# A change to a kernel

A Trainium2 kernel in Tile. Each change is traced through the code before it is run; then its result is given, and at the end why.

## The inputs

From the reference program:

~~~python
D_MODEL = 1024
BATCH = 1
SEQ = 512
DEPTH = 1
GM_GROUPS = 4
GM_DIM = 128
GM_WIDTH = GM_GROUPS * GM_DIM
GM_CHUNK = 128
GDN_HEADS = 4
GDN_DK = 128
GDN_DV = 128
GDN_QK_WIDTH = GDN_HEADS * GDN_DK
GDN_V_WIDTH = GDN_HEADS * GDN_DV
GDN_CONV = 4
GDN_CHUNK = 64
D_MIX = GM_WIDTH + GDN_V_WIDTH
IN_SPLITS = (GM_WIDTH, 2 * GM_WIDTH, 2 * GM_WIDTH + GDN_QK_WIDTH, 2 * GM_WIDTH + 2 * GDN_QK_WIDTH, 2 * GM_WIDTH + 2 * GDN_QK_WIDTH + GDN_V_WIDTH, 2 * GM_WIDTH + 2 * GDN_QK_WIDTH + 2 * GDN_V_WIDTH, 2 * GM_WIDTH + 2 * GDN_QK_WIDTH + 2 * GDN_V_WIDTH + GDN_HEADS)
IN_COLS = IN_SPLITS[-1] + GDN_HEADS
N_EXPERTS = 32
TOP_K = 4
D_FF = D_MODEL
SWIGLU_LIMIT = 7.0
SWIGLU_ALPHA = 1.702
MOE_BLOCK = 256
N_MOD = 6
EPS = 1e-6
kernel_name = 'hybrid_gmlp_gdn_moe_adaln'
_drawn_inputs = setup_inputs
def setup_inputs(seed: int = 0) -> dict:
    key = jax.random.key(seed)
    ks = jax.random.split(key, 24)
    L, D = DEPTH, D_MODEL
    def nrm(k, shape, s):
        return s * jax.random.normal(k, shape, jnp.float32)
    return {
        'x': nrm(ks[0], (BATCH, SEQ, D), 1.0),
        'c': nrm(ks[1], (BATCH, D), 1.0),
        'w_ada': nrm(ks[2], (L, D, N_MOD * D), 0.5 * D ** -0.5),
        'b_ada': nrm(ks[3], (L, N_MOD * D), 0.02),
        'norm1_w': 1.0 + nrm(ks[4], (L, D), 0.05),
        'w_in': nrm(ks[5], (L, D, IN_COLS), D ** -0.5),
        'gm_vnorm_w': 1.0 + nrm(ks[6], (L, GM_GROUPS, GM_DIM), 0.05),
        'gm_w_spatial': nrm(ks[7], (L, GM_GROUPS, GM_CHUNK, GM_CHUNK), GM_CHUNK ** -0.5),
        'gm_b_spatial': 1.0 + nrm(ks[8], (L, GM_GROUPS, GM_CHUNK), 0.1),
        'gdn_conv_w': nrm(ks[9], (L, GDN_CONV, 2 * GDN_QK_WIDTH + GDN_V_WIDTH), GDN_CONV ** -0.5),
        'gdn_a_log': jnp.log(jax.random.uniform(ks[10], (L, GDN_HEADS), jnp.float32, 1.0, 16.0)),
        'gdn_dt_bias': jnp.log(jnp.expm1(jax.random.uniform(ks[11], (L, GDN_HEADS), jnp.float32, 1e-3, 1e-1))),
        'gdn_onorm_w': 1.0 + nrm(ks[12], (L, GDN_DV), 0.05),
        'w_out': nrm(ks[13], (L, D_MIX, D), D_MIX ** -0.5),
        'norm2_w': 1.0 + nrm(ks[14], (L, D), 0.05),
        'w_router': nrm(ks[15], (L, D, N_EXPERTS), D ** -0.5),
        'b_router': nrm(ks[16], (L, N_EXPERTS), 0.01),
        'w_gu': nrm(ks[17], (L, N_EXPERTS, D, 2 * D_FF), D ** -0.5),
        'b_gu': nrm(ks[18], (L, N_EXPERTS, 2 * D_FF), 0.02),
        'w_down': nrm(ks[19], (L, N_EXPERTS, D_FF, D), D_FF ** -0.5),
        'b_down': nrm(ks[20], (L, N_EXPERTS, D), 0.02),
        'norm_f_w': 1.0 + nrm(ks[21], (D,), 0.05),
    }
def setup_inputs(seed=0):
    import zlib
    import numpy as np
    out = dict(_drawn_inputs(seed))
    spreads = {}
    factors = {'norm1_w': 2.702,
     'gm_vnorm_w': 6.891,
     'gm_b_spatial': 2.859,
     'gdn_dt_bias': 3.218,
     'gdn_onorm_w': 5.553,
     'b_router': 36.959,
     'b_gu': 47.136,
     'b_down': 56.497,
     'norm2_w': 6.921}
    for name, (base, spread) in spreads.items():
        noise = np.random.default_rng([zlib.crc32(name.encode()), seed]).standard_normal(out[name].shape)
        drawn = base * np.exp(spread * noise) if base else spread * noise
        out[name] = jnp.asarray(drawn.astype(out[name].dtype))
    for name, factor in factors.items():
        out[name] = (out[name] * factor).astype(out[name].dtype)
    return out
~~~

## The kernel

This version passes the check below. Parts that the changes do not touch are left out, as marked.

~~~python
from contextlib import ExitStack
import concourse.bass as bass
import concourse.tile as tile
from concourse import mybir
F32 = mybir.dt.float32
F32R = mybir.dt.float32r
BF16 = mybir.dt.bfloat16
I32 = mybir.dt.int32
U32 = mybir.dt.uint32
AF = mybir.ActivationFunctionType
OP = mybir.AluOpType
AX = mybir.AxisListType
PSUM = bass.MemoryType.PSUM
DRAM = bass.MemoryType.DRAM
P = 128
SEQ = 512
D = 1024
KC = D // P
NT = SEQ // P
NE = 32
TOPK = 4
EPS = 1e-6
NEG = -1e30
COL_U, COL_GV, COL_Q, COL_K, COL_V, COL_Z, COL_AB = 0, 512, 1024, 1536, 2048, 2560, 3072
N_CHUNK = 8
CH = 64
# ... lines 27 to 32 stand in the diff
def row_bcast(src, offset, n, parts=P):
    return bass.AP(tensor=src.tensor, offset=src.offset + offset, ap=[[0, parts], [1, n]])
def hybrid_block(tc, x, c, w_ada, b_ada, norm1_w, w_in, gm_vnorm_w, gm_w_spatial, gm_b_spatial,
                 gdn_conv_w, gdn_a_log, gdn_dt_bias, gdn_onorm_w, w_out, norm2_w, w_router,
                 b_router, w_gu, b_gu, w_down, b_down, norm_f_w, out, dbg=None, n_exp=NE):
    nc = tc.nc
    V, S, G, T = nc.vector, nc.scalar, nc.gpsimd, nc.tensor
    top = ExitStack()
    const = top.enter_context(tc.tile_pool(name="const", bufs=1, side="left"))
    r0 = top.enter_context(tc.tile_pool(name="r0", bufs=1, side="left"))
    ry = ExitStack()
    yp = ry.enter_context(tc.tile_pool(name="yp", bufs=1, side="right"))
    pps = ExitStack()
    psB = pps.enter_context(tc.tile_pool(name="psB", bufs=8, space=PSUM))
# ... lines 47 to 49 left out
    def mm(o, l, r, start=True, stop=True):
        T.matmul(o, l, r, start=start, stop=stop, skip_group_check=True)
    def bank(shape=None):
        return psB.tile(shape or [P, 512], F32, name="bank", tag="bank")
    def rsqrt(dst, src, pool):
        shp = [P, src.free_size()]
        a = pool.tile(shp, F32, name=f"rs{shp[1]}", bufs=2)
        y = pool.tile(shp, F32, name=f"ry{shp[1]}", bufs=2)
        V.tensor_scalar(a.bitcast(I32), src.bitcast(I32), 1, None, op0=OP.logical_shift_right)
        V.tensor_scalar(y.bitcast(I32), a.bitcast(I32), -1.0, 1597463007.0, op0=OP.mult, op1=OP.add)
        for i in range(3):
            V.scalar_tensor_tensor(a, y, -0.5, y, op0=OP.mult, op1=OP.mult)
            V.tensor_tensor(a, a, src, op=OP.mult)
            V.scalar_tensor_tensor(dst if i == 2 else y, a, 1.5, y, op0=OP.add, op1=OP.mult)
    pro = ExitStack()
    pp = pro.enter_context(tc.tile_pool(name="pro", bufs=1, side="right", reuse_waits="tile"))
    pre = ExitStack()
    pq = pre.enter_context(tc.tile_pool(name="pre", bufs=1, side="right"))
# ... lines 68 to 79 left out
    def load_ada1(half):
        for k in range(KC):
            w = pq.tile([P, 2, 512], F32, name="ada1", bufs=12)
            nc.sync.dma_start(w, w_ada[0, k * P:(k + 1) * P, 0:2048].rearrange(
                "p (s h c) -> p s h c", s=2, h=2)[:, :, half, :])
            ada1[half, k] = w
    load_ada1(0)
    jp = pp.tile([P, P], I32, name="jp")
    G.iota(jp, pattern=[[1, P]], base=0, channel_multiplier=-1)
    ident = const.tile([P, P], F32, name="ident")
    V.tensor_scalar(ident, jp, 0.0, None, op0=OP.is_equal)
    ones = pp.tile([P, P], F32, name="ones")
    V.memset(ones, 1.0)
    one_col = ones[:, 0:1]
    cols_ps = bank([P, 125])
    T.transpose(cols_ps, vt, ident[0:125, 0:125])
    cols = const.tile([P, 125], F32, name="cols")
    V.tensor_copy(cols, cols_ps)
    c_act = const.tile([P, KC], F32, name="c_act")
    S.activation(c_act, cols[:, 0:8], AF.Silu)
    n1c, n2c, onc, bac = cols[:, 8:16], cols[:, 16:24], cols[:, 72:73], cols[:, 73:121]
    def convc(j, blk):
# ... lines 102 to 114 stand in the diff
    def w_cols(c0):
        return w_in[0, :, c0:c0 + 256]
# ... lines 117 to 124 stand in the diff
    n_used = [0]
    def ahead(n):
        while len(ready) < min(n_used[0] + n, len(order)):
            src, i = order[len(ready)]
            f = len(ready) - n_in
            g1f = (f // 2) % 2
            ready.append(load_half(src, i, g1row[:, None, g1f * 512:(g1f + 1) * 512].to_broadcast([P, 2, 512])
                                   if f >= 0 else None))
    def take():
        ahead(3)
        n_used[0] += 1
        return ready[n_used[0] - 1]
    def proj_half(ps, w, i, j):
        hi, lo = w
        js = slice(j * P, (j + 1) * P)
        n = 0
        for a, b in ((hi, hhi), (lo, hhi), (hi, hlo)):
            for k in range(4):
                mm(ps, a[:, k, js], b[:, i * 4 + k, :], start=i == 0 and n == 0, stop=i == 1 and n == 11)
                n += 1
    hT = r0.tile([P, KC, SEQ], F32, name="hT", tag="f16")
# ... lines 146 to 148 left out
        S.activation(sq, xts[t], AF.Square, accum_out=ss[:, t:t + 1])
    V.tensor_scalar(ss, ss, 1.0 / D, EPS, op0=OP.mult, op1=OP.add)
    rsqrt(ss, ss, pq)
    for t in range(NT):
        V.tensor_scalar(xts[t], xts[t], ss[:, t:t + 1], None, op0=OP.mult)
    for kk in range(2):
        for t in range(NT):
            ps = bank([P, 4, P])
            for j in range(4):
                k = kk * 4 + j
                T.transpose(ps[:, j, :], xts[t][:, k * P:(k + 1) * P], ident)
            S.activation(hT[:, kk * 4:kk * 4 + 4, t * P:(t + 1) * P], ps, AF.Copy)
    sel2 = const.tile([P, 2], F32, name="sel2")
    V.tensor_tensor(sel2[:, 0:1], ident[:, 0:1], ident[:, 32:33], op=OP.add)
    V.tensor_tensor(sel2[:, 1:2], ident[:, 64:65], ident[:, 96:97], op=OP.add)
    g1row = pp.tile([P, D], F32, name="g1row")
# ... lines 165 to 167 left out
    hhi = yp.tile([P, KC, SEQ], F32R, name="hhi", tag="hi16")
    hlo = yp.tile([P, KC, SEQ], F32R, name="hlo", tag="lo16")
    def modulate(half):
        mrow = bank()
        for k in range(KC):
            for s_ in range(2):
                g = s_ * 2 + k % 2
                mm(mrow[g * 32:g * 32 + 32, :], c_act[:, k:k + 1].to_broadcast([P, 32]),
                   ada1[half, k][:, s_, :], start=k < 2, stop=k >= KC - 2)
        mrs = pq.tile([P, 512], F32, name="mrs")
        V.tensor_copy(mrs, mrow)
        mc = bank([P, 4, 2])
        for j in range(4):
            mm(mc[:, j, :], mrs[:, j * P:(j + 1) * P], sel2)
        ks = slice(half * 4, half * 4 + 4)
        V.tensor_tensor(sh1[:, ks], mc[:, :, 0], bac[:, half * 4:half * 4 + 4], op=OP.add)
        V.tensor_tensor(s1[:, ks], mc[:, :, 1], bac[:, 8 + half * 4:12 + half * 4], op=OP.add)
        V.scalar_tensor_tensor(s1[:, ks], s1[:, ks], 1.0, n1c[:, ks], op0=OP.add, op1=OP.mult)
        for k in range(half * 4, half * 4 + 4):
            V.tensor_scalar(hT[:, k, :], hT[:, k, :], s1[:, k:k + 1], sh1[:, k:k + 1],
                            op0=OP.mult, op1=OP.add)
            S.activation(hhi[:, k, :], hT[:, k, :], AF.Copy)
            V.tensor_tensor(hlo[:, k, :], hT[:, k, :], hhi[:, k, :].bitcast(F32), op=OP.subtract)
# ... lines 191 to 193 left out
    fps = [bank() for _ in range(6)]
    for f in range(3):
        w = take()
# ... lines 197 to 201 left out
    pre.close()
    gds = ExitStack()
    gd = gds.enter_context(tc.tile_pool(name="gd", bufs=1, side="right", reuse_waits="tile"))
    ivs = ExitStack()
    iv = ivs.enter_context(tc.tile_pool(name="iv", bufs=1, side="right", reuse_waits="tile"))
    jp64 = gd.tile([P, CH], I32, name="jp64")
    V.tensor_copy(jp64[0:64, :], jp[0:64, 0:64])
    V.tensor_copy(jp64[64:128, :], jp[64:128, 64:128])
    tri64 = gd.tile([P, CH], F32, name="tri64")
    V.tensor_scalar(tri64, jp64, 0.0, None, op0=OP.is_ge)
    strict64 = gd.tile([P, CH], F32, name="strict64")
    V.tensor_scalar(strict64, jp64, 0.0, None, op0=OP.is_gt)
    id64 = gd.tile([P, CH], F32, name="id64")
    V.tensor_scalar(id64, jp64, 0.0, None, op0=OP.is_equal)
    mneg = gd.tile([P, CH], BF16, name="mneg")
    V.tensor_scalar(mneg, jp64, 0.0, NEG, op0=OP.is_lt, op1=OP.mult)
    ident_b = gd.tile([P, P], BF16, name="ident_b")
    V.tensor_copy(ident_b, ident)
# ... lines 220 to 224 left out
    V.scalar_tensor_tensor(tribd, jp, 0.0, bd1, op0=OP.is_ge, op1=OP.mult)
    ii = gd.tile([P, 32], I32, name="ii")
    G.iota(ii, pattern=[[1, 32]], base=0, channel_multiplier=0)
    pi = gd.tile([P, 32], I32, name="pi")
    G.iota(pi, pattern=[[0, 32]], base=0, channel_multiplier=1)
    id32 = gd.tile([P, 32], F32, name="id32")
    lvl = gd.tile([P, 5, 32], F32, name="lvl")
# ... lines 232 to 243 left out
    V.tensor_scalar(lvl, lvl, 0.0, None, op0=OP.max)
# ... lines 245 to 250 left out
        t = gd.tile([P, SEQ], F32, name="cv", tag="cv", bufs=3)
        S.activation(t, ps, AF.Copy, scale=convc(3, blk))
# ... lines 253 to 257 left out
    def bc_col(a, n):
        return a[:, :, None].to_broadcast([P, a.shape[1], n])
# ... lines 260 to 280 left out
        G.iota(si, pattern=[[1, 2], [4, 2], [2, 2]], base=0, channel_multiplier=0)
        sp = gd.tile([16, 8], I32, name="sp")
        G.iota(sp, pattern=[[0, 8]], base=0, channel_multiplier=1)
        V.tensor_scalar(sp, sp, 7, None, op0=OP.bitwise_and)
# ... lines 285 to 295 left out
        for ch in range(N_CHUNK):
# ... lines 297 to 306 left out
        V.tensor_scalar(tmp(2), tmp(1), 2.0, None, op0=OP.add)
        V.reciprocal(tmp(3), tmp(2))
        V.tensor_tensor(tmp(4), tmp(1), tmp(3), op=OP.mult)
        V.tensor_tensor(tmp(5), tmp(4), tmp(4), op=OP.mult)
# ... lines 311 to 313 left out
        V.scalar_tensor_tensor(tmp(6), tmp(6), 1.0, tmp(4), op0=OP.add, op1=OP.mult)
        V.tensor_scalar(ga, ga, 0.0, None, op0=OP.max)
        V.scalar_tensor_tensor(ga, tmp(6), 2.0, ga, op0=OP.mult, op1=OP.add)
# ... lines 317 to 320 left out
        S.activation(tmp(7), beta, AF.Exp, scale=-1.0)
        V.tensor_scalar(tmp(7), tmp(7), 1.0, None, op0=OP.add)
# ... lines 323 to 341 left out
    V.tensor_scalar(trif, jp, 0.0, None, op0=OP.is_ge)
    bsp = gd.tile([P, 4, P], F32, name="bsp")
# ... lines 344 to 349 left out
    def ada_rest():
        free = [0, 1, 2, 3]
        steps = [(part, k) for part in range(2, 6) for k in range(KC)]
# ... lines 353 to 359 left out
        for part in range(2, 6):
# ... lines 361 to 400 left out
            if part == 2:
                for half in range(2):
                    fs = slice(half * 512, (half + 1) * 512)
                    ps = bank()
                    mm(ps, ones, acc[:, fs])
                    V.tensor_tensor(g1row[:, fs], g1row[:, fs], ps, op=OP.add)
            elif part == 5:
                for half in range(2):
                    fs = slice(half * 512, (half + 1) * 512)
                    ps = bank()
                    mm(ps, ones, acc[:, fs])
                    V.tensor_tensor(g2f[:, fs], g2f[:, fs], ps, op=OP.add)
            else:
                ps = bank([P, KC])
                for i in range(KC):
                    mm(ps[:, i:i + 1], acc[:, i * P:(i + 1) * P], one_col)
                dst = sh2 if part == 3 else s2
                V.tensor_tensor(dst, ps, bac[:, part * 8:part * 8 + 8], op=OP.add)
                if part == 4:
                    V.scalar_tensor_tensor(s2, s2, 1.0, n2c, op0=OP.add, op1=OP.mult)
            free.append(ab_)
            yield
    background = ada_rest()
    def rep(m, n):
        return m[:, None, :].to_broadcast([P, n, m.shape[1]])
    kT = gd.tile([P, N_CHUNK, 2, 2, CH], F32, name="kT", tag="kz")
    qT = gd.tile([P, N_CHUNK, 2, 2, CH], F32, name="qT")
    vT = gd.tile([P, N_CHUNK, 2, 2, CH], F32, name="vT", tag="vo")
    def proj(use):
        ps = [bank() for _ in range(2)]
        for i in range(2):
            w = take()
            for j in range(2):
                proj_half(ps[j], w, i, j)
                if i:
                    late.append(lambda j=j: use(j, ps[j]))
                yield
    def conv_to(dst, hp, base):
        return lambda hb, ps: conv_silu(ps, base + hp * 2 + hb, dst[:, :, hp, hb, :])
    def first_fill():
        yield from proj(conv_to(qT, 1, 0))
        for hp in range(2):
            yield from proj(conv_to(vT, hp, 8))
    fill_from = [first_fill()]
    late = []
    n_back = 2
    def fill(n):
        for i in range(n):
            if fill_from:
                done = late[:]
                late.clear()
                if next(fill_from[0], fill_from) is fill_from:
                    fill_from.pop(0)
                for f in done:
                    f()
            for _ in range(n_back):
                next(background, None)
# ... lines 458 to 461 left out
    for f in range(3):
        w = take()
        for hb in range(2):
            proj_half(fps[f * 2 + hb], w, 1, hb)
            for g in late:
                g()
            late.clear()
            use = conv_to(*((kT, f, 4) if f < 2 else (qT, 0, 0)))
            late.append(lambda use=use, hb=hb, ps=fps[f * 2 + hb]: use(hb, ps))
# ... lines 471 to 474 left out
    fill(1)
    pw = bank([P, 4, P])
    for g in range(4):
        T.transpose(pw[:, g, :], wsl[:, g, :], ident)
    V.tensor_tensor(wsT, pw, rep(trif, 4), op=OP.mult)
    NC2 = N_CHUNK * 2
    gcf, egf = gcol.rearrange("p c h -> p (c h)"), eg.rearrange("p c h -> p (c h)")
    bef = beta.rearrange("p c h -> p (c h)")
    gt = iv.tile([P, NC2, CH], F32, name="gt", tag="gt")
    dec = gd.tile([P, NC2, CH], F32, name="dec")
    decs = iv.tile([P, NC2, CH], F32, name="decs", tag="xf")
    V.tensor_tensor(gt, bc_col(gaf, CH), rep(tri64, NC2), op=OP.mult)
    for g in range(2):
        gs = slice(g * 8, g * 8 + 8)
        gr = bank([P, 8, CH])
        mm(gr, ident_b, rep(mneg, 8), start=True, stop=False)
        mm(gr, bd1, gt[:, gs, :], start=False, stop=True)
        V.tensor_tensor(dec[:, gs, :], gr, bc_col(gcf[:, gs], CH), op=OP.subtract)
        S.activation(dec[:, gs, :], dec[:, gs, :], AF.Exp)
        G.tensor_tensor(decs[:, gs, :], dec[:, gs, :], rep(strict64, 8), op=OP.mult)
    ssk = gd.tile([P, 2, NC2], F32, name="ssk")
    nrm = gd.tile([P, 7, NC2], F32, name="nrm")
    rk, rq, rki, b2, brk, kd, bkd = (nrm[:, i, :] for i in range(7))
    mt = iv.tile([P, NC2, CH], F32, name="mt", tag="mt")
    scr = iv.tile([P, NC2, CH], F32, name="scr", tag="gt")
    for g in range(2):
        gs = slice(g * 8, g * 8 + 8)
        kk = bank([P, 8, CH])
        for c8 in range(8):
            ch, hp = divmod(g * 8 + c8, 2)
            for hb in range(2):
                mm(kk[hb * 64:hb * 64 + 64, c8, :], kT[:, ch, hp, hb, :], kT[:, ch, hp, hb, :])
        V.tensor_tensor(scr[:, gs, :], kk, rep(id64, 8), op=OP.mult)
        V.tensor_tensor(mt[:, gs, :], kk, decs[:, gs, :], op=OP.mult)
    V.tensor_reduce(ssk[:, 0, :], scr, axis=AX.X, op=OP.add)
    V.tensor_scalar(ssk[:, 0, :], ssk[:, 0, :], EPS, None, op0=OP.add)
    fill(1)
    rsqrt(rk, ssk[:, 0, :], gd)
    V.tensor_tensor(brk, bef, rk, op=OP.mult)
    V.tensor_tensor(b2, brk, rk, op=OP.mult)
    V.tensor_tensor(mt, mt, bc_col(b2, CH), op=OP.mult)
    V.tensor_tensor(rki, ssk[:, 0, :], rk, op=OP.mult)
    V.tensor_tensor(kd, edf, rk, op=OP.mult)
    V.tensor_tensor(bkd, brk, kd, op=OP.mult)
    fill(1)
    md = iv.tile([P, NC2, 32], F32, name="md")
# ... lines 521 to 533 stand in the diff
    for gs in halves:
        turn(gs)
    fill(1)
    for n in range(4):
        p1s = []
        for gs in halves:
            p1 = bank([P, 8, 32])
            p1s.append(p1)
# ... lines 542 to 548 stand in the diff
        p2s = []
        for gs in halves:
            p2 = bank([P, 8, 32])
            p2s.append(p2)
            for c8 in range(8):
                for q in range(4):
                    r = slice(q * 32, q * 32 + 32)
                    mm(p2[r, c8, :], w1[r, gs.start + c8, :], xtd[r, gs.start + c8, :])
        for gs, p2 in zip(halves, p2s):
            V.tensor_tensor(xtd[:, gs, :], xtd[:, gs, :], p2, op=OP.subtract)
            turn(gs)
        fill(1)
    q_lo = [slice(hb * 64, hb * 64 + 32) for hb in range(2)]
    q_hi = [slice(hb * 64 + 32, hb * 64 + 64) for hb in range(2)]
    p1 = bank([P, NC2, 32])
    for cc in range(NC2):
        for a, b in zip(q_lo, q_hi):
            mm(p1[b, cc, :], mt[a, cc, 32:64], xd[a, cc, :])
    for b in q_hi:
        S.activation(w1[b], p1[b], AF.Copy)
    fill(1)
    p2 = bank([P, NC2, 32])
    for cc in range(NC2):
        for a, b in zip(q_lo, q_hi):
            mm(p2[a, cc, :], w1[b, cc, :], xtd[b, cc, :])
    xf = iv.tile([P, NC2, CH], F32, name="xf", tag="xf")
    for b in q_hi:
        V.memset(xf[b, :, 0:32], 0.0)
    for a, b in zip(q_lo, q_hi):
        G.tensor_copy(xf[a, :, 0:32], xtd[a])
        G.tensor_copy(xf[b, :, 32:64], xtd[b])
        V.tensor_scalar(xf[a, :, 32:64], p2[a], -1.0, None, op0=OP.mult)
    xfe = iv.tile([P, NC2, CH], F32, name="xfe", tag="gt")
    xfv = gd.tile([P, NC2, CH], F32, name="xfv")
    V.tensor_tensor(xfe, xf, bc_col(egf, CH), op=OP.mult)
    V.tensor_tensor(xfv, xf, bc_col(rki, CH), op=OP.mult)
    while fill_from:
        fill(1)
    qkt = gd.tile([P, NC2, CH], F32, name="qkt")
    scr = iv.tile([P, NC2, CH], F32, name="scr2", tag="mt")
    for g in range(4):
        gs = slice(g * 4, g * 4 + 4)
        kk = bank([P, 4, 2, CH])
        for c4 in range(4):
            ch, hp = divmod(g * 4 + c4, 2)
            for hb in range(2):
                r = slice(hb * 64, hb * 64 + 64)
                mm(kk[r, c4, 0], qT[:, ch, hp, hb, :], qT[:, ch, hp, hb, :])
                mm(kk[r, c4, 1], kT[:, ch, hp, hb, :], qT[:, ch, hp, hb, :])
        V.tensor_tensor(scr[:, gs, :], kk[:, :, 0, :], rep(id64, 4), op=OP.mult)
        V.tensor_tensor(qkt[:, gs, :], kk[:, :, 1, :], dec[:, gs, :], op=OP.mult)
    V.tensor_reduce(ssk[:, 1, :], scr, axis=AX.X, op=OP.add)
    V.tensor_scalar(ssk[:, 1, :], ssk[:, 1, :], EPS, None, op0=OP.add)
    rsqrt(rq, ssk[:, 1, :], gd)
    G.tensor_tensor(qkt, qkt, bc_col(rk, CH), op=OP.mult)
    ktk = gd.tile([P, NC2, P], F32, name="ktk")
    vtk = gd.tile([P, NC2, P], F32, name="vtk")
    for src, dst in ((kT, ktk), (vT, vtk)):
        for g in range(4):
            pk = bank([P, 4, P])
            for c4 in range(4):
                ch, hp = divmod(g * 4 + c4, 2)
                T.transpose(pk[:, c4, :], src[:, ch, hp].rearrange("p b i -> p (b i)"), ident)
            S.activation(dst[:, g * 4:g * 4 + 4, :], pk, AF.Copy)
    nz = gd.tile([P, 2, NC2, CH], F32, name="nz", tag="kz")
    for g in range(2):
        for hb in range(2):
            r = slice(hb * 64, hb * 64 + 64)
            pz = bank([P, 8, CH])
            for c8 in range(8):
                mm(pz[:, c8, :], ktk[r, g * 8 + c8, :], xfe[r, g * 8 + c8, :])
            S.activation(nz[:, hb, g * 8:g * 8 + 8, :], pz, AF.Copy, scale=-1.0)
    ivs.close()
    xp = top.enter_context(tc.tile_pool(name="xp", bufs=1, side="left", reuse_waits="tile"))
# ... lines 623 to 627 left out
    V.tensor_copy(sel_i, ident[0:96, 0:96])
# ... lines 629 to 631 left out
    def bias_parts():
        for q in range(6):
            src = b_down[0, :, (q - 4) * 512:(q - 3) * 512] if q > 3 else b_gu[0, :, q * 512:(q + 1) * 512]
            bf = gd.tile([96, 512], F32, name="bf", tag="cv", bufs=3)
# ... lines 636 to 638 left out
            yield
            V.tensor_copy(bo, bf)
            V.tensor_tensor(bf[0:64], bf[0:64], bo[0:64], op=OP.subtract)
            V.tensor_copy(bo[0:64], bf[0:64])
            yield
            V.tensor_tensor(bf[0:32], bf[0:32], bo[0:32], op=OP.subtract)
            V.tensor_copy(bo[0:32], bf[0:32])
            yield
    for _ in background:
        pass
    yy = r0.tile([P, KC, SEQ], F32, name="yy", tag="f16")
    ya, yb = yy[:, 0:4], yy[:, 4:8]
    yhi = yp.tile([P, KC, SEQ], F32R, name="yhi", tag="hi16")
    ylo = yp.tile([P, KC, SEQ], F32R, name="ylo", tag="lo16")
# ... lines 653 to 660 stand in the diff
        pgs = [bank([P, 2, 256]) for _ in range(2)]
        for i in range(2):
            hi, lo = take()
            for t in range(NT):
                n = 0
                for a, b in ((hhi, hi), (hhi, lo), (hlo, hi)):
                    for k in range(4):
                        mm(pgs[t // 2][:, t % 2, :], a[:, i * 4 + k, t * P:(t + 1) * P], b[:, k, :],
                           start=i == 0 and n == 0 and t % 2 == 0, stop=i == 1 and n == 11)
                        n += 1
                if t % 2:
                    yield
        def norm():
            for tp in range(2):
                gv = gd.tile([P, 2, 2, P], F32, name="gv", bufs=2)
                S.activation(gv.rearrange("p t a b -> p t (a b)"), pgs[tp], AF.Gelu)
                gsq = gd.tile([P, 4, P], F32, name="gsq")
                gss = gd.tile([P, 4], F32, name="gss", bufs=2)
                gvf = gv.rearrange("p t a b -> p (t a) b")
                V.tensor_tensor(gsq, gvf, gvf, op=OP.mult)
                V.tensor_reduce(gss, gsq, axis=AX.X, op=OP.add)
                V.tensor_scalar(gss, gss, 1.0 / P, EPS, op0=OP.mult, op1=OP.add)
                rsqrt(gss, gss, gd)
                V.tensor_tensor(gvf, gvf, bc_col(gss, P), op=OP.mult)
                then.append((half, tp * 2 * P, gv))
        late.append(norm)
    def gate_mix(half, t0, gv):
        pz = bank([P, 2, 2, P])
# ... lines 689 to 701 stand in the diff
        n = 0
        for i, (hi, lo) in enumerate(w):
            for a, b in ((yhi, hi), (ylo, hi), (yhi, lo)):
                for k in range(2):
                    mm(ps, a[:, part * 4 + i * 2 + k, ts], b[:, k, :], start=n == 0, stop=n == 11)
                    n += 1
# ... lines 708 to 732 stand in the diff
                late.append(out_mm(0, w, f, t))
                yield
    fill_from.append(second_fill())
    background = bias_parts()
    n_back = 1
    st = gd.tile([P, 2, 2, P], F32, name="st")
    oo = gd.tile([P, NC2, P], F32, name="oo", tag="vo")
# ... lines 740 to 745 stand in the diff
        po = bank([P, 2, 2, P])
        vk = gd.tile([P, 2, P], F32, name="vk", bufs=2)
        vn = gd.tile([P, 2, P], F32, name="vn", bufs=2)
        for hb, hp in pairs:
            mm(pv[rows[hb], hp, :], xfv[rows[hb], ch * 2 + hp, :], vtk[rows[hb], ch * 2 + hp, :],
               start=hp == 0, stop=ch == 0)
        if ch:
            for hb, hp in pairs:
                mm(pv[rows[hb], hp, :], nz[:, hb, ch * 2 + hp, :], st[:, hb, hp, :], start=False, stop=True)
        V.tensor_tensor(vk, pv, bc_col(bkd[:, c2], P), op=OP.mult)
        fill(1)
        if ch:
            for hb, hp in pairs:
                mm(po[rows[hb], 0, hp, :], qT[:, ch, hp, hb, :], st[:, hb, hp, :])
        V.tensor_tensor(vn, pv, bc_col(brk[:, c2], P), op=OP.mult)
        if ch < N_CHUNK - 1:
            for hb in range(2):
                ps = bank([P, 2, P])
                for hp in range(2):
                    mm(ps[:, hp, :], ktk[rows[hb], ch * 2 + hp, :], vk[rows[hb], hp, :])
                if ch:
                    for hp in range(2):
                        V.scalar_tensor_tensor(st[:, hb, hp, :], st[:, hb, hp, :], egl[:, hb, ch, hp:hp + 1],
                                               ps[:, hp, :], op0=OP.mult, op1=OP.add)
                else:
                    V.tensor_copy(st[:, hb], ps)
        fill(2)
        for hb, hp in pairs:
            mm(po[rows[hb], 1, hp, :], qkt[rows[hb], ch * 2 + hp, :], vn[rows[hb], hp, :])
        if ch:
            for hp in range(2):
                S.activation(oo[:, ch * 2 + hp, :], po[:, 0, hp, :], AF.Copy, scale=eg[:, ch, hp:hp + 1])
            V.tensor_tensor(oo[:, c2, :], oo[:, c2, :], po[:, 1], op=OP.add)
        else:
            V.tensor_copy(oo[:, c2, :], po[:, 1])
# ... lines 781 to 809 stand in the diff
    inv = xp.tile([P, NT], F32, name="inv")
    posm = xp.tile([P, NT, NE], F32, name="posm")
    wts = xp.tile([P, NT, TOPK], F32, name="wts")
    slots = xp.tile([P, NT, TOPK], I32, name="slots")
    cnt = xp.tile([1, NE], I32, name="cnt")
    offs = xp.tile([1, NE], I32, name="offs")
    cls = xp.tile([1, NE], I32, name="cls")
# ... lines 817 to 822 left out
    moe_sb = ExitStack()
    wpa = moe_sb.enter_context(tc.tile_pool(name="wpa", bufs=1, side="left", reuse_waits="tile"))
    ring = [wpa.tile([P, 2048], F32, name=f"ring{i}") for i in range(N_EARLY)]
    ids = {0: 0}
    def load_chunk(i):
        p, j = divmod(i, 12)
        if p >= n_exp:
            return
        t = ring[i % N_RING]
        e = bass.ds(ids[p], 1) if p else slice(0, 1)
        if j < KC:
            nc.sync.dma_start(t, w_gu[0, e, j * P:(j + 1) * P, :].rearrange("e p c -> (e p) c"))
        else:
            j -= KC
            nc.sync.dma_start(t.rearrange("p (k c) -> p k c", k=2),
                              w_down[0, e, j * 256:(j + 1) * 256, :].rearrange("e (k p) c -> p (e k) c", p=P))
    op = ExitStack()
    ow = op.enter_context(tc.tile_pool(name="ow", bufs=1, side="left", reuse_waits="tile"))
    iota_i = ow.tile([P, P], I32, name="iota_i")
    G.iota(iota_i, pattern=[[1, P]], base=0, channel_multiplier=0)
# ... lines 843 to 846 left out
    V.tensor_scalar(strict_b, jp, 0.0, None, op0=OP.is_gt)
# ... lines 848 to 851 left out
    wr = ow.tile([P, KC, NE], F32, name="wr")
    S.dma_start(wr, w_router[0].rearrange("(k p) e -> p k e", p=P))
    wr2 = ow.tile([P, KC, NE], F32, name="wr2")
    V.tensor_tensor(wr2, wr, s2[:, :, None].to_broadcast([P, KC, NE]), op=OP.mult)
    lb = ow.tile([P, NE], F32, name="lb")
    S.dma_start(lb, row_bcast(b_router, 0, NE))
    lps = bank([P, NE])
# ... lines 859 to 866 stand in the diff
    def norm2(t):
        xt = ow.tile([P, D], F32, name="xt", bufs=2)
        ss = ow.tile([P, 2], F32, name="ss2", bufs=2)
        S.activation(xt, x2[t], AF.Square, accum_out=ss[:, 0:1])
        V.tensor_scalar(ss[:, 0:1], ss[:, 0:1], 1.0 / D, EPS, op0=OP.mult, op1=OP.add)
        rsqrt(ss[:, 1:2], ss[:, 0:1], ow)
        V.tensor_scalar(xt, x2[t], ss[:, 1:2], None, op0=OP.mult)
        V.tensor_tensor(inv[:, t:t + 1], ss[:, 0:1], ss[:, 1:2], op=OP.mult)
        xns.append(xt)
    def parts(t):
        S.activation(xhi[:, t, :], xns[t], AF.Copy)
        xlo[t] = xp.tile([P, D], F32R, name=f"xlo{t}", tag=f"x2_{t}")
        G.tensor_tensor(xlo[t], xns[t], xhi[:, t, :].bitcast(F32), op=OP.subtract)
    def logits(t):
        xnT = ow.tile([P, KC, P], F32, name="xnT", bufs=2)
        for kk in range(2):
            ps = bank([P, 4, P])
            for j in range(4):
                k = kk * 4 + j
                T.transpose(ps[:, j, :], xns[t][:, k * P:(k + 1) * P], ident)
            S.activation(xnT[:, kk * 4:kk * 4 + 4, :], ps, AF.Copy)
        lps = bank([P, NE])
        for k in range(KC):
            mm(lps, xnT[:, k, :], wr2[:, k, :], start=k == 0, stop=k == KC - 1)
        lg = ow.tile([P, NE], F32, name="lg", bufs=2)
        V.tensor_tensor(lg, lps, lb, op=OP.add)
        if dbg is not None and "lg" in dbg:
            G.dma_start(dbg["lg"][t * P:(t + 1) * P, :], lg)
        mx = ow.tile([P, 8], F32, name="mx", bufs=4)
        ix = ow.tile([P, 8], U32, name="ix", bufs=2)
        V.max(mx, lg)
        V.max_index(ix, mx, lg)
        V.tensor_copy(ixf[:, t, :], ix[:, 0:TOPK])
        m = ow.tile([P, NE], F32, name="m", bufs=4)
        V.tensor_scalar(m, iota32, ixf[:, t, 0:1], None, op0=OP.is_equal)
        for k in range(1, TOPK):
            V.scalar_tensor_tensor(m, iota32, ixf[:, t, k:k + 1], m, op0=OP.is_equal, op1=OP.add)
        V.tensor_copy(mb[:, t, :], m)
        return mx, m
    def places(t, m):
        for u in range(t):
            mm(pos_ps[:, t, :], ones_b, mb[:, u, :], start=u == 0, stop=False)
        mm(pos_ps[:, t, :], strict_b, mb[:, t, :], start=t == 0, stop=True)
        V.scalar_tensor_tensor(posm[:, t, :], pos_ps[:, t, :], 1.0, m, op0=OP.add, op1=OP.mult)
        V.tensor_scalar(posm[:, t, :], posm[:, t, :], -1.0, None, op0=OP.add)
    def weights(t, mx):
        nm = ow.tile([P, 8], F32, name="nm", bufs=2)
        V.tensor_scalar(nm[:, 0:1], mx[:, 0:1], -1.0, None, op0=OP.mult)
# ... lines 915 to 947 stand in the diff
    V.tensor_scalar(clsf, cnt_ps[0:1, :], 32.0, None, op0=OP.is_gt)
    for b in (64.0, 96.0, 128.0, 160.0):
        V.scalar_tensor_tensor(clsf, cnt_ps[0:1, :], b, clsf, op0=OP.is_gt, op1=OP.add)
    V.tensor_copy(cls, clsf)
    V.tensor_copy(cntf, cnt_ps)
    for t in range(NT):
        weights(t, routed[t][0])
    if dbg is not None and "x2" in dbg:
        for t in range(NT):
# ... lines 957 to 959 left out
            G.dma_start(dbg["x2"][:, t, :], xd_)
    man.__exit__(None, None, None)
    op.close()
    pps.close()
    if not n_exp:
        moe_sb.close()
        top.close()
        return
    mp = moe_sb.enter_context(tc.tile_pool(name="mp", bufs=2, side="right", reuse_waits="tile"))
    psT2 = moe.enter_context(tc.tile_pool(name="psT2", bufs=2, space=PSUM))
    psG = moe.enter_context(tc.tile_pool(name="psG", bufs=6, space=PSUM))
    dp = moe.enter_context(tc.tile_pool(name="dp", bufs=1, space=DRAM))
    n_rows = SEQ * TOPK
    y_rows = dp.tile([n_rows + CAP, D], F32, name="y_rows")
    def row_slice(row, n):
        return slice(row, row + n) if isinstance(row, int) else bass.ds(row, n)
    def gather(pcol, n, h):
# ... lines 977 to 980 left out
        for b in range(2):
# ... lines 982 to 985 left out
            S.activation(xg[:, b, :], gp_, AF.Copy)
        def finish(b):
            tp = psT2.tile([P, 4, P], F32, name="t")[:, :, 0:n]
            for j in range(4):
                T.transpose(tp[:, j], xg[:, b, j * P:(j + 1) * P], ident[0:n, 0:n])
            cs = slice(b * 4, b * 4 + 4)
# ... lines 992 to 995 left out
    def split_w(w):
        hi = mp.tile([P, 512], F32R, name="whi", bufs=SPLIT_BUFS)
        lo = mp.tile([P, 512], F32R, name="wlo", bufs=SPLIT_BUFS)
        S.activation(hi, w, AF.Copy)
        n_split[0] += 1
        (V if n_split[0] % POOL_EVERY else G).tensor_tensor(lo, w, hi.bitcast(F32), op=OP.subtract)
        return hi, lo
# ... lines 1003 to 1014 left out
    class Unit:
# ... lines 1016 to 1021 left out
        def gu_start(self):
            n, w = self.n, self.w
            ps = [psG.tile([P, 512], F32, name="gu") for _ in range(2 if n == 64 else 1)]
            if n == 64:
                self.gate, self.up = ps[0], ps[1]
            else:
                self.gate, self.up = ps[0][:, 0:w], ps[0][:, w:2 * w]
            self.both = None if n == 64 else ps[0].rearrange("p (i c) -> p i c", i=2)
# ... lines 1030 to 1044 left out
        def turn(self):
            nj = self.w // P
            t = psG.tile([P, 4, P], F32, name="gu")[:, 0:nj]
            for j in range(nj):
                T.transpose(t[:, j, :], self.a[:, j * P:(j + 1) * P], ident)
            self.at = mp.tile([P, 4, P], F32, name="at", tag="hx", bufs=1)[:, 0:nj]
            S.activation(self.at, t, AF.Copy)
# ... lines 1052 to 1055 left out
        def down_start(self):
            self.dn = psG.tile([P, 512], F32, name="gu")[:, 0:self.w]
# ... lines 1058 to 1069 left out
    class Wide:
# ... lines 1071 to 1074 left out
        def gu_start(self):
            self.gu = [psG.tile([P, 512], F32, name="gu")[0:self.n] for _ in range(4)]
            for c in range(4):
                mm(self.gu[c], self.lsel, b3[:, c * 512:(c + 1) * 512], True, False)
        def gu_chunk(self, k, wt):
            hh, hl = self.h[k]
            for c in range(4):
                hi, lo = split_w(wt[:, c * 512:(c + 1) * 512])
# ... lines 1083 to 1086 left out
        def turn(self):
            n = self.n
            self.at = mp.tile([P, KC, P], F32R, name="ati", bufs=1)[:, :, 0:n]
            self.al = mp.tile([P, KC, P], F32R, name="atl", bufs=1)[:, :, 0:n]
            for c in range(2):
                t = psG.tile([P, 4, P], F32, name="gu")[:, :, 0:n]
                for j in range(4):
                    T.transpose(t[:, j, :], self.a[:, (c * 4 + j) * P:(c * 4 + j + 1) * P], ident[0:n, 0:n])
                cs = slice(c * 4, c * 4 + 4)
                S.activation(self.at[:, cs, :], t, AF.Copy)
                V.tensor_tensor(self.al[:, cs, :], t, self.at[:, cs, :].bitcast(F32), op=OP.subtract)
        def down_start(self):
            self.dn = [psG.tile([P, 512], F32, name="gu")[0:self.n] for _ in range(2)]
            for c in range(2):
                mm(self.dn[c], self.lsel, b3[:, 2 * D + c * 512:2 * D + (c + 1) * 512], True, False)
        def down_chunk(self, f, src):
            for c in range(2):
                hi, lo = split_w(src[:, c * 512:(c + 1) * 512])
# ... lines 1105 to 1182 left out
        V.scalar_tensor_tensor(key, cntf, 32.0, io, op0=OP.mult, op1=OP.subtract)
# ... lines 1184 to 1187 left out
        V.scalar_tensor_tensor(tmp, key, a, one, op0=OP.is_gt, op1=OP.mult, accum_out=b)
        V.tensor_scalar(a, b, 2.0, 3.0, op0=OP.mult, op1=OP.add)
        V.tensor_scalar(c, b, -2.0, 60.0, op0=OP.mult, op1=OP.add)
        V.tensor_tensor(a, a, c, op=OP.min)
        V.tensor_scalar(c, b, -1.0, 31.0, op0=OP.mult, op1=OP.add)
        V.scalar_tensor_tensor(a, c, 1.0, a, op0=OP.min, op1=OP.max)
        V.tensor_scalar(o_pm, io, a, None, op0=OP.is_equal)
# ... lines 1195 to 1210 left out
    def order_slots():
        pt = psT2.tile([P, 4, P], F32, name="t")[0:NE]
# ... lines 1213 to 1302 left out
        S.activation(sq, a, AF.Square, accum_out=ss)
        V.tensor_scalar(ss, ss, 1.0 / D, EPS, op0=OP.mult, op1=OP.add)
        rsqrt(ss, ss, fp)
        V.scalar_tensor_tensor(a, a, ss, nf, op0=OP.mult, op1=OP.mult)
# ... lines 1307 to 1313 left out
def kernel(**inputs):
# ... lines 1315 to 1319 left out
    for name in _INS:
        a = _np.ascontiguousarray(inputs[name])
        arrays[f"in_{name}_dram"] = a
        args.append(nc.dram_tensor(f"in_{name}_dram", a.shape, mybir.dt.from_np(a.dtype),
                                   kind="ExternalInput").ap())
    for i, (shape, dtype) in enumerate(_OUTS):
        args.append(nc.dram_tensor(f"out_{i}_dram", shape, mybir.dt.from_np(_np.dtype(dtype)),
# ... lines 1327 to 1331 left out
~~~

## The check

Each version is built for the chip and then run in the instruction-level simulator with its race detector on. The run must end, and the outputs must be finite and agree with the reference within bounds. A version can fail by a data race, a semaphore race, a deadlock, NaN or inf, wrong values, a read of memory that it has not written, or a refusal by the build. The simulator fills memory that was never written with NaN and refuses most reads of bytes that still belong to an earlier tile. Tile gives a tile its slot at its first write; tiles of one tag take their slots in the order in which the code first writes them, while other ready work may be reordered; a deadlock over slots is found when the kernel is built.

## Change 1, to the kernel above

~~~diff
--- before.py
+++ after.py
@@ -27,6 +27,9 @@
 CAP = 512
 UNIT = 64
 N_RING = 13
+N_W = 4
+N_STAGE = 2
+N_MS = 3
 N_EARLY = 8
 SPLIT_BUFS = 3
 POOL_EVERY = 1000
@@ -102,13 +105,13 @@
         return cols[:, 24 + j * 12 + blk:25 + j * 12 + blk]
     def load_half(src, i, mul=None):
         nk = src.shape[0] // P // 2
-        w = pp.tile([P, 1024], F32, name="w", bufs=3)
+        w = pp.tile([P, 1024], F32, name="w", bufs=N_STAGE)
         w3 = w.rearrange("p (k c) -> p k c", k=nk)
         nc.sync.dma_start(w3, src[i * nk * P:(i + 1) * nk * P, :].rearrange("(k p) c -> p k c", p=P))
         if mul is not None:
             G.tensor_tensor(w3, w3, mul, op=OP.mult)
-        hi = pp.tile([P, 1024], F32R, name="whi", bufs=3)
-        lo = pp.tile([P, 1024], F32R, name="wlo", bufs=3)
+        hi = pp.tile([P, 1024], F32R, name="whi", bufs=N_W)
+        lo = pp.tile([P, 1024], F32R, name="wlo", bufs=N_W)
         S.activation(hi, w, AF.Copy)
         G.tensor_tensor(lo, w, hi.bitcast(F32), op=OP.subtract)
         return hi.rearrange("p (k c) -> p k c", k=nk), lo.rearrange("p (k c) -> p k c", k=nk)
@@ -117,8 +120,8 @@
     def w_mix(part, f):
         return w_out[0, part * 512:(part + 1) * 512, f * 512:(f + 1) * 512]
     order = [(w_cols(c0), i) for i in range(2) for c0 in (COL_K, COL_K + 256, COL_Q)]
-    order += [(w_cols(c0), i) for c0 in (COL_Q + 256, COL_V, COL_V + 256, COL_U, COL_U + 256, COL_GV, COL_GV + 256,
-                                         COL_Z, COL_Z + 256) for i in range(2)]
+    order += [(w_cols(c0), i) for c0 in (COL_Q + 256, COL_V, COL_V + 256, COL_Z, COL_Z + 256, COL_GV, COL_GV + 256,
+                                         COL_U, COL_U + 256) for i in range(2)]
     n_in = len(order)
     order += [(w_mix(part, f), i) for part in range(2) for f in range(2) for i in range(2)]
     ready = []
@@ -521,13 +524,14 @@
     xtd = iv.tile([P, NC2, 32], F32, name="xtd")
     xd = iv.tile([P, NC2, 32], F32, name="xd")
     w1 = iv.tile([P, NC2, 32], F32, name="w1")
-    ms = iv.tile([P, 4, NC2, 32], F32, name="ms")
+    ms = []
     V.tensor_scalar(md, mt[:, :, 0:32], qm[:, 0:1], None, op0=OP.mult)
     V.scalar_tensor_tensor(md, mt[:, :, 32:64], qm[:, 1:2], md, op0=OP.mult, op1=OP.add)
     V.tensor_tensor(xtd, md, rep(lvl[:, 0, :], NC2), op=OP.mult)
     V.scalar_tensor_tensor(xtd, xtd, -1.0, rep(id32, NC2), op0=OP.mult, op1=OP.add)
     for n in range(4):
-        G.tensor_tensor(ms[:, n], md, rep(lvl[:, n + 1, :], NC2), op=OP.mult)
+        ms.append(iv.tile([P, NC2, 32], F32, name="ms", bufs=N_MS))
+        G.tensor_tensor(ms[n], md, rep(lvl[:, n + 1, :], NC2), op=OP.mult)
     def turn(gs):
         V.transpose(xd[:, gs, :].rearrange("p c i -> p (c i)"), xtd[:, gs, :].rearrange("p c i -> p (c i)"))
     halves = [slice(0, 8), slice(8, 16)]
@@ -542,7 +546,7 @@
             for c8 in range(8):
                 for q in range(4):
                     r = slice(q * 32, q * 32 + 32)
-                    mm(p1[r, c8, :], ms[r, n, gs.start + c8, :], xd[r, gs.start + c8, :])
+                    mm(p1[r, c8, :], ms[n][r, gs.start + c8, :], xd[r, gs.start + c8, :])
         for gs, p1 in zip(halves, p1s):
             S.activation(w1[:, gs, :], p1, AF.Copy)
         fill(1)
@@ -653,8 +657,18 @@
     def split_y(k):
         S.activation(yhi[:, k, :], yy[:, k, :], AF.Copy)
         V.tensor_tensor(ylo[:, k, :], yy[:, k, :], yhi[:, k, :].bitcast(F32), op=OP.subtract)
-    def gelu_to(half):
-        return lambda j, ps: S.activation(ya[:, half * 2 + j, :], ps, AF.Gelu)
+    def split_yt(t):
+        ts = slice(t * P, (t + 1) * P)
+        S.activation(yhi[:, 4:8, ts], yb[:, :, ts], AF.Copy)
+        V.tensor_tensor(ylo[:, 4:8, ts], yb[:, :, ts], yhi[:, 4:8, ts].bitcast(F32), op=OP.subtract)
+    def gelu_times(half):
+        def use(j, ps):
+            k = half * 2 + j
+            u = gd.tile([P, SEQ], F32, name="gu", tag="cv", bufs=3)
+            S.activation(u, ps, AF.Gelu)
+            V.tensor_tensor(ya[:, k, :], ya[:, k, :], u, op=OP.mult)
+            split_y(k)
+        return use
     def silu_to(half):
         return lambda j, ps: S.activation(yb[:, half * 2 + j, :], ps, AF.Silu)
     def gate_value(half, then):
@@ -689,13 +703,10 @@
         for t in range(2):
             for j in range(2):
                 mm(pz[:, j, t, :], gv[:, t, j, :], wsT[:, half * 2 + j, :])
-        zt = gd.tile([P, 2, 2, P], F32, name="zt", tag="gsq")
         for j in range(2):
             g = half * 2 + j
-            V.scalar_tensor_tensor(zt[:, j], pz[:, j], cols[:, 121 + g:122 + g],
-                                   rep(bsp[:, g, :], 2), op0=OP.mult, op1=OP.add)
-        yv = ya[:, half * 2:half * 2 + 2, t0:t0 + 2 * P]
-        V.tensor_tensor(yv, yv, zt.rearrange("p a t s -> p a (t s)"), op=OP.mult)
+            V.scalar_tensor_tensor(ya[:, g, t0:t0 + 2 * P].rearrange("p (t s) -> p t s", t=2), pz[:, j],
+                                   cols[:, 121 + g:122 + g], rep(bsp[:, g, :], 2), op0=OP.mult, op1=OP.add)
     def out_mm(part, w, f, t):
         ts, fs = slice(t * P, (t + 1) * P), slice(f * 512, f * 512 + 512)
         ps = bank()
@@ -708,25 +719,18 @@
         return lambda: V.tensor_tensor(x2[t][:, fs], x2[t][:, fs], ps, op=OP.add)
     def second_fill():
         for half in range(2):
-            yield from proj(gelu_to(half))
+            yield from proj(silu_to(half))
         then = []
         yield from gate_value(0, then)
-        n = 0
-        for _ in gate_value(1, then):
-            yield
-            n += 1
-            if n in (3, 4):
-                gate_mix(*then.pop(0))
-        n = 0
-        for half in range(2):
-            for _ in proj(silu_to(half)):
+        for steps in (gate_value(1, then), proj(gelu_times(0))):
+            n = 0
+            for _ in steps:
                 yield
                 n += 1
-                if n in (3, 4):
+                if n in (2, 3):
                     gate_mix(*then.pop(0))
-                elif 5 <= n:
-                    split_y(n - 5)
-        split_y(3)
+        yield from proj(gelu_times(1))
+        yield
         for f in range(2):
             w = [take(), take()]
             for t in range(NT):
@@ -740,6 +744,26 @@
     sso = gd.tile([P, NC2], F32, name="sso")
     rows = [slice(0, 64), slice(64, 128)]
     pairs = [(hb, hp) for hb in range(2) for hp in range(2)]
+    on = gd.tile([P, 2, NC2], F32, name="on")
+    V.tensor_scalar(on[:, 0, :], rq, float(P) ** -0.5, None, op0=OP.mult)
+    V.tensor_tensor(on[:, 1, :], on[:, 0, :], on[:, 0, :], op=OP.mult)
+    def out_norm(t):
+        gs = slice(t * 4, t * 4 + 4)
+        on0, on1 = on[:, 0, gs], on[:, 1, gs]
+        V.tensor_tensor(on1, on1, sso[:, gs], op=OP.mult)
+        V.tensor_scalar(on1, on1, 1.0 / P, EPS, op0=OP.mult, op1=OP.add)
+        rsqrt(on1, on1, gd)
+        V.tensor_tensor(on0, on0, on1, op=OP.mult)
+        V.tensor_tensor(oo[:, gs, :], oo[:, gs, :], bc_col(on0, P), op=OP.mult)
+        def turn():
+            pt = bank([P, 2, 4, CH])
+            for c4 in range(4):
+                T.transpose(pt.rearrange("p a b i -> p (a b i)")[:, c4 * P:(c4 + 1) * P], oo[:, t * 4 + c4, :], ident)
+            for c in range(2):
+                t0 = (t * 2 + c) * CH
+                V.scalar_tensor_tensor(yb[:, :, t0:t0 + CH], pt[:, c], onc, yb[:, :, t0:t0 + CH],
+                                       op0=OP.mult, op1=OP.mult)
+        return turn
     for ch in range(N_CHUNK):
         c2 = slice(ch * 2, ch * 2 + 2)
         pv = bank([P, 2, P])
@@ -781,29 +805,28 @@
         for hp in range(2):
             osq = gd.tile([P, P], F32, name="osq", bufs=2)
             S.activation(osq, oo[:, ch * 2 + hp, :], AF.Square, accum_out=sso[:, ch * 2 + hp:ch * 2 + hp + 1])
+        fill(1)
+        if ch % 2:
+            turn_o = out_norm(ch // 2)
+            if ch < N_CHUNK - 1:
+                late.append(turn_o)
+        if ch == N_CHUNK - 2:
+            split_yt(0)
+            split_yt(1)
     while fill_from:
         fill(1)
     for f in late:
         f()
     for _ in background:
         pass
-    on = gd.tile([P, 2, NC2], F32, name="on")
-    V.tensor_scalar(on[:, 0, :], rq, float(P) ** -0.5, None, op0=OP.mult)
-    V.tensor_tensor(on[:, 1, :], on[:, 0, :], on[:, 0, :], op=OP.mult)
-    V.tensor_tensor(on[:, 1, :], on[:, 1, :], sso, op=OP.mult)
-    V.tensor_scalar(on[:, 1, :], on[:, 1, :], 1.0 / P, EPS, op0=OP.mult, op1=OP.add)
-    rsqrt(on[:, 1, :], on[:, 1, :], gd)
-    V.tensor_tensor(on[:, 0, :], on[:, 0, :], on[:, 1, :], op=OP.mult)
-    for g in range(4):
-        gs = slice(g * 4, g * 4 + 4)
-        V.tensor_tensor(oo[:, gs, :], oo[:, gs, :], bc_col(on[:, 0, gs], P), op=OP.mult)
-        pt = bank([P, 2, 4, CH])
-        for c4 in range(4):
-            T.transpose(pt.rearrange("p a b i -> p (a b i)")[:, c4 * P:(c4 + 1) * P], oo[:, g * 4 + c4, :], ident)
-        for c in range(2):
-            t0 = (g * 2 + c) * CH
-            V.scalar_tensor_tensor(yb[:, :, t0:t0 + CH], pt[:, c], onc, yb[:, :, t0:t0 + CH],
-                                   op0=OP.mult, op1=OP.mult)
+    split_yt(2)
+    w = [take() for _ in range(4)]
+    adds = []
+    for t in range(3):
+        adds.append(out_mm(1, w[0:2], 0, t))
+        if t == 0:
+            turn_o()
+            split_yt(3)
     gds.close()
     xhi = r0.tile([P, NT, D], F32R, name="xhi", tag="f16")
     xlo = [None] * NT
@@ -859,8 +882,6 @@
     for k in range(KC):
         mm(lps, sh2[:, k:k + 1].to_broadcast([P, P]), wr[:, k, :], start=k == 0, stop=k == KC - 1)
     V.tensor_tensor(lb, lb, lps, op=OP.add)
-    for k in range(4, KC):
-        split_y(k)
     pos_ps = bank([P, NT, NE])
     cnt_ps = bank([NE, NE])
     xns = []
@@ -915,33 +936,32 @@
         S.activation(nm[:, 4:8], mx[:, 0:4], AF.Exp, bias=nm[:, 0:1], accum_out=nm[:, 1:2])
         V.reciprocal(nm[:, 2:3], nm[:, 1:2])
         V.tensor_scalar(wts[:, t, :], nm[:, 4:8], nm[:, 2:3], None, op0=OP.mult)
-    w = [take(), take()]
-    adds = [out_mm(1, w, 0, t) for t in range(NT)]
-    w = [take(), take()]
     for i in range(N_EARLY):
         load_chunk(i)
     routed = []
+    def route(t):
+        routed.append(logits(t))
+        parts(t)
+        if t:
+            places(t - 1, routed[t - 1][1])
     for t in range(NT):
-        adds.append(out_mm(1, w, 1, t))
-        adds.pop(0)()
-    pro.close()
-    ry.close()
-    wpb = moe_sb.enter_context(tc.tile_pool(name="wpb", bufs=1, side="right", reuse_waits="tile"))
-    ring += [wpb.tile([P, 2048], F32, name=f"ring{i}") for i in range(N_EARLY, N_RING)]
-    for i in range(N_EARLY, min(N_RING, 12)):
-        load_chunk(i)
-    for t in range(NT):
+        if t == NT - 1:
+            adds.append(out_mm(1, w[0:2], 0, t))
         adds[t]()
+        out_mm(1, w[2:4], 1, t)()
+        if t == NT - 1:
+            pro.close()
+            ry.close()
+            wpb = moe_sb.enter_context(tc.tile_pool(name="wpb", bufs=1, side="right", reuse_waits="tile"))
+            ring += [wpb.tile([P, 2048], F32, name=f"ring{i}") for i in range(N_EARLY, N_RING)]
+            for i in range(N_EARLY, min(N_RING, 12)):
+                load_chunk(i)
         norm2(t)
-        if t:
-            routed.append(logits(t - 1))
-            parts(t - 1)
         if t > 1:
-            places(t - 2, routed[t - 2][1])
-    routed.append(logits(NT - 1))
-    parts(NT - 1)
-    for t in (NT - 2, NT - 1):
-        places(t, routed[t][1])
+            route(t - 2)
+    route(NT - 2)
+    route(NT - 1)
+    places(NT - 1, routed[NT - 1][1])
     for t in range(NT):
         mm(cnt_ps, ones_b[:, 0:NE], mb[:, t, :], start=t == 0, stop=t == NT - 1)
     V.tensor_copy(cnt, cnt_ps[0:1, :])
~~~

### Trace

1. Hunks in order.
 - Constants N_W=4, N_STAGE=2, N_MS=3.
 - `load_half`: stage tag "w" 3 to 2 slots, "whi"/"wlo" 3 to 4 slots, 4 KiB each per partition, pool `pp`.
 - `order`: Z columns move ahead of GV, U goes last.
 - `ms`: one 8 KiB tile becomes four 2 KiB tiles on three slots; the matmul reads `ms[n][r, ...]`.
 - `split_yt`, `gelu_times` are new; `u` uses tag "cv".
 - `gate_mix` writes `ya` directly.
 - `second_fill` is reordered.
 - `on` and `out_norm` now stand before the chunk loop, which calls `out_norm` and has a fourth `fill`; part-1 output matmuls start before `gds.close()`.
 - `split_y(4..7)` leaves the router section.
 - Routing is deferred: `route(t - 2)` after `norm2(t)`; `pro`/`ry` close at t=3.

2. Column order. The first six halves are K, K+256, Q. `first_fill` takes 6..11 (Q+256, V, V+256). `second_fill` takes 12..15 for silu (Z), 16..19 for the two `gate_value` (GV), 20..23 for `gelu_times` (U). These match the new list, so `n_in` is still 24. Halves 24..31 run part, f, i, and `(f // 2) % 2` still picks the `g1row` half. Half 24 is loaded at the take of 22, after `for _ in background: pass`, so `g1row` is final.

3. Weight slots, four per tag. The take of 25 raises `ready` to 28, so half 27 needs the slot of 23, whose readers in `proj(gelu_times(1))` are already in the code. The take of 26 loads 28, needing 24; all `out_mm` with f=0 precede it. The four takes after the loop have 28 and 29 loaded, then load 30 (needs 26) and 31 (needs 27); both were finished by `while fill_from`. The four then live together in four slots and nothing is loaded after them. The stage tile is read only inside `load_half`, so two slots close.

4. `ms`. The loop writes ms[0..3] before any `mm(p1...)`. Does ms[3] wait for ever for ms[0]? Its slot frees after the n=0 matmuls. Those need `ms[0]`, `xd` (from `V.transpose` of `xtd`) and a bank. `xtd` comes from `md`, `lvl`, `id32`; none is derived from ms[3]. The dependency graph has no cycle: ms[0] readers, then the ms[3] write, then its reader at n=3. The ms[3] write takes the slot that ms[0] frees, so Tile orders that write after the ms[0] reads.

5. Fill timetable, numbering fills of `second_fill` from 1. Silu takes fills 1..8; `gate_value(0)` 9..12; `gate_value(1)` starts in 13. In fill 13 the resumed `gate_value(0)` appends `norm`; fill 14 runs it after its `next`, putting two entries in `then`. n=2 is tested in fill 15 and n=3 in fill 16: both pops find an entry. Fill 17 appends the second `norm` and starts `proj(gelu_times(0))`; fill 18 runs it; fills 19 and 20 pop. No empty pop.

6. Who writes `ya` before `ya * u`? For half 0 gate_mix covers tokens 0..255 in fill 15 and 256..511 in fill 16. `use(0)` for k=0 is appended in fill 19 and runs in fill 20. For k=2,3 gate_mix ran in fills 19 and 20, and the uses come at fills 24 and 25. The bare `yield` occupies fill 25, so `split_y(3)` runs there, before the first part-0 `out_mm` in fill 26. The product is the former one with factors swapped.
 The new output view is [P, 2, 128], the same as `pz[:, j]` and `rep(bsp[:, g, :], 2)`; one tensor input is in PSUM, which the Trainium skill's PSUM page allows VectorE.

7. `yhi`/`ylo` share one slot with `hhi`/`hlo`. The first `split_y` (fill 20) precedes the last `hhi` reads (through fill 24). A cycle? The remaining projections need weights 21..23 and banks. Their banks are freed by `S.activation(u, ps, AF.Gelu)`, by the norms and by chunk code, none of which reads `yhi`. `u` is freed by the multiply on `ya`, also before the split. The first matmuls reading `yhi` write banks in fill 26, after the last `hhi` reader in bank order. So the split can be delayed and everything else drains.

8. `out_norm`. At ch=1, gs is 0..3, the `sso` columns of chunks 0 and 1. `on` is initialised from `rq`, final before the loop. Late then holds the last silu use, then `turn_o`; fill 9 runs them in that order, so all of `yb` is written before being multiplied. ch=3 and ch=5 append turns 1 and 2, run at ch=4 and ch=6. At ch=6 `split_yt(0)`, `split_yt(1)` follow their turns. There are 32 loop fills against 33 yields, so no appended turn meets an empty `fill_from`. After the loop `split_yt(2)` follows turn 2; at t=0 `turn_o()` is turn 3, then `split_yt(3)`. `out_mm(1, ..., 0, 3)` is issued later. Every slice of `yhi[:, 4:8]` has a writer before its reader.

9. Banks, eight of one tag. In the chunk loop the worst code-order set is four gate banks with `po`, below eight. In the tail three pending `adds` banks stand beside `turn_o`'s bank, then `lps`. During routing there are `pos_ps`, the remaining adds, two or three logits banks; `cnt_ps` is first written last. Each `places` call completes its own columns before the next start flag clears bits, as the skill's PSUM page requires.

10. `xt` has two slots, and the new loop writes xt of norm2(2) before `route(0)` reads xns[0]. Is that a deadlock? xt[2] waits for `logits(0)` and `parts(0)`. Those need `wr2`, `xnT`, banks, `xhi` (slot of `yy`, last read by `split_yt(3)`) and `xlo[0]` (slot of x2[0], last read by norm2(0)). None needs norm2(2): its `ss2` and rsqrt temporaries are used by norm2 only. The bank written just before, `out_mm(1, w[2:4], 1, 2)`, is drained by its own add. The same holds for xt[3] behind route(1). It costs overlap, but there is no cycle unless program order were forced. `man` is a context whose entry is left out, so that cannot be excluded from its lines.

11. Routing indices: route(0) at t=2, route(1) with places(0) at t=3, then routes 2 and 3 with places 1 and 2, then places(3). `adds[3]` is appended before use. At t=3 `pro.close()` and `ry.close()` come after the last reads of weights and `yhi`, in LIFO order on the right side.

12. Space: `pp` grows 4 KiB, `iv` shrinks 2 KiB. The total cannot be formed from the printed lines, so it stays an open risk.

13. Weighing. Order, indices, late calls and writers all close. The riskiest accesses are the fourth `ms` on three slots and the third `xt` on two; both close because the readers that free the slot, `mm(p1[...], ms[n]...)` at n=0 and `route(t - 2)`, depend on nothing behind the blocked write. What remains is a build refusal for space, or a deadlock if program order were enforced. The forecast is a pass.

Verdict before the run: it passes the check (chance of passing: 75 in 100).

### Result

The version passed the check.

## Why change 1 passed

A near version read memory that it had not written, or went out of bounds:

~~~text
RuntimeError: Attempt to read data for sbuf tensor yhi_1991 (id: 181) accessed memory that's potentially conflicting with
  - hhi_197 (line 171, 
~~~

From that version to this one:

~~~diff
--- before.py
+++ after.py
@@ -731,4 +731,5 @@
                     gate_mix(*then.pop(0))
         yield from proj(gelu_times(1))
+        yield
         for f in range(2):
             w = [take(), take()]
~~~

The riskiest place is the hand-over from the last `proj(gelu_times(1))` matmuls to the first part-0 `out_mm`. `fill` copies `late`, resumes the generator, and only then runs the copied callbacks. The callback for k=3, which calls `split_y(3)`, is appended in fill 24 and therefore runs at the end of fill 25. The bare `yield` leaves fill 25 with no matmuls of its own, so `yhi[:, 3, :]` and `ylo[:, 3, :]` are written before fill 26 issues `out_mm(0, w, f, t)`. Its i=1, k=1 trip reads row 3.

The near version lacks only that `yield`. There, fill 25 resumes straight into `w = [take(), take()]` and the first `out_mm`, and `split_y(3)` comes afterwards. `yhi` shares tag "hi16" with `hhi` in a pool with one slot per tag, so row 3 still holds `hhi` bytes. The message says exactly this: a read for `yhi` conflicts with `hhi`. It does not name the row; row 3 follows from the code.

The deciding rule comes from the code and the checker: for most reads, a tile's bytes must be written through that tile, in the order the code issues them, before they are read. Tile orders accesses but supplies no write that comes too late.

The other deferred callbacks also precede their readers.

On a chip. No chip run of this version is shown, and a pass in the simulator leaves that open.

The trace in hindsight. The forecast was right. Step 6 decided it: the use for k=3 runs in fill 25 and the first part-0 `out_mm` comes in fill 26. The recount of yields gives 8 + 4 + 4 + 4 + 4 + 1 + 8 = 33, as stated.

Step 9 is false in one place: "three pending `adds` banks stand beside `turn_o`'s bank". `turn_o()` is called at t == 0, when one add is pending; three are pending only later, at `lps`. The conclusion on banks is unaffected.

Steps 10 and 12 left doubts resting on unprinted lines, the entry of `man` and the space total. The pass settles both for the build: no deadlock and no refusal for space.

To carry over. When a generator's callbacks are deferred by one resumption, count for the last callback of each stage whether it runs before the next stage's first reader of the bytes it writes. Do this above all where the new tile reuses the slot of an older one.
